# A change to a kernel

A Trainium2 kernel in Tile. Each change is traced through the code before it is run; then its result is given, and at the end why.

## The reference

~~~python
import numpy as np
def setup_inputs():
    B, N = 8, 2176
    return {
        "a": np.random.randn(B, N, N).astype(np.float32),
        "b": np.random.randn(B, N, N).astype(np.float32),
    }
def reference(a, b):
    prod = np.matmul(a, b)
    traces = np.diagonal(prod, axis1=1, axis2=2).sum(axis=-1)
    return traces.astype(np.float32)
import numpy as _np_drawn
_drawn = setup_inputs
def setup_inputs():
    _np_drawn.random.seed(228853995)
    return _drawn()
~~~

## The kernel

This version passes the check below.

~~~python
from contextlib import ExitStack
import concourse.bass as bass
import concourse.tile as tile
from concourse import mybir
from concourse.ordered_engine_set import OrderedEngineSet
from concourse._compat import with_exitstack
class Counted:
    def __init__(self, nc, name):
        self.sem, self.count = nc.alloc_semaphore(name), 0
    def by(self, ins, n=1):
        ins.then_inc(self.sem, n)
        self.count += n
        return self.count
@with_exitstack
def kernel_body(
    ctx: ExitStack,
    tc: tile.TileContext,
    a: bass.AP,
    b: bass.AP,
    out: bass.AP,
):
    nc = tc.nc
    P = 128
    BATCH, N, N2 = a.shape
    assert N == N2 and N % P == 0
    NT = N // P
    SIX, FIVE = 6, 5
    TWICE = 2 * SIX
    assert TWICE + FIVE == NT
    LAST = BATCH - 1
    FIRST = 2
    bf16 = mybir.dt.bfloat16
    f32 = mybir.dt.float32
    MUL, ADD = mybir.AluOpType.mult, mybir.AluOpType.add
    SLOTS = 3
    ON_TENSOR, TAKEN, CLOSE = 4, 5, 6
    SHARE = N - ON_TENSOR * P
    def sbuf(name, shape, dtype):
        return nc.alloc_sbuf_tensor(name, shape, dtype).ap()
    def psum(name, shape):
        return nc.alloc_psum_tensor(name, shape, f32).ap()
    at = sbuf("at", [P, NT, N], bf16)
    a_six = sbuf("a_six", [P, TWICE, N], bf16)
    rows_b = sbuf("rows_b", [P, NT, N], bf16)
    five, b_six = rows_b[:, 0:FIVE, :], rows_b[:, FIVE:, :]
    identity32 = sbuf("identity32", [P, P], f32)
    identity16 = sbuf("identity16", [P, P], bf16)
    ones = sbuf("ones", [P, 1], f32)
    sums = sbuf("sums", [P, TAKEN * BATCH], f32)
    late = sbuf("late", [P, 8], f32)
    diagonal = sbuf("diagonal", [P, P], bf16)
    result = sbuf("result", [P, BATCH], f32)
    slots = [psum(f"aT{k}", [P, 8, P]) for k in range(SLOTS)]
    trace_ps = psum("trace", [P, 4 * P])[:, 0:P]
    total = psum("total", [P, 4 * P])[0:1, 0:TAKEN * BATCH]
    groups = [(0, SIX, FIVE), (SIX * P, SIX, FIVE + SIX), (TWICE * P, FIVE, 0)]
    def tiles_of(rows, start, m):
        words = rows.bitcast(f32)
        dst = at[:, :, start:start + P * m].rearrange("q v (p r) -> q v p r", r=m)
        pairs, singles = [], []
        for first, bm, v in groups:
            if bm % 2 == 0:
                for t in range(bm // 2):
                    pairs.append((v + 2 * t, first // 2 + t, bm // 2))
            else:
                singles += [(v + r, first + r, bm) for r in range(bm)]
        for v, c0, step in pairs:
            yield (
                [(f32, r, words[:, r, c0:c0 + step * (P - 1) + 1:step]) for r in range(m)],
                dst[:, v:v + 2, :, :],
                lambda ps: ps[:, 0:m, :].bitcast(bf16).rearrange("q r (p s) -> q s p r", s=2),
            )
        each = 16 // m
        for at0 in range(0, len(singles), each):
            some = singles[at0:at0 + each]
            yield (
                [
                    (bf16, n * m + r, rows[:, r, c0:c0 + step * (P - 1) + 1:step])
                    for n, (_, c0, step) in enumerate(some) for r in range(m)
                ],
                dst[:, some[0][0]:some[0][0] + len(some), :, :],
                lambda ps, k=len(some): ps.bitcast(bf16).rearrange("q a b -> q (a b)")[
                    :, 0:k * m * P
                ].rearrange("q (n r p) -> q n p r", r=m, p=P),
            )
    six_tiles = [
        t for g in range(2)
        for t in tiles_of(a_six[:, g * SIX:(g + 1) * SIX, :], g * SIX * P, SIX)
    ]
    five_tiles = list(tiles_of(five, TWICE * P, FIVE))
    tiles = five_tiles + six_tiles
    EACH, HEAD = len(tiles), len(five_tiles)
    NECK = HEAD + len(six_tiles) // 2
    on_vector = [n for n in range(EACH) if n % 4 == 3]
    on_scalar = [n for n in range(EACH) if n not in on_vector]
    assert HEAD - 1 in on_vector and on_scalar[-1] == EACH - 1
    UPTO_HEAD = 1 + on_vector.index(HEAD - 1)
    def flat(t):
        return t.rearrange("p r k -> p (r k)")
    def six(src):
        return src[0:TWICE * P, :].rearrange("(g p r) k -> p g (r k)", g=2, r=SIX)
    def rows_of(src, start, m, r0, r1):
        return src[start:start + P * m, :].rearrange("(p r) k -> p (r k)", r=m)[:, r0 * N:r1 * N]
    by_twos = "p (g r) k -> p g (r k)"
    class Piece:
        def __init__(self, v0, v1, lo=0, hi=N):
            self.v0, self.v1, self.lo, self.hi = v0, v1, lo, hi
            start, m, base = next(g for g in groups if g[2] <= v0 < g[2] + g[1])
            r0, r1 = v0 - base, v1 - base
            assert r1 <= m and (v1 - v0 == 1 or (lo, hi) == (0, N))
            self.dst = flat(rows_b[:, v0:v1, :])[:, lo:hi + (v1 - v0 - 1) * N]
            src = b[LAST, start:start + P * m, :].rearrange("(p r) k -> p (r k)", r=m)
            self.src = src[:, r0 * N + lo:(r1 - 1) * N + hi]
    END = NT - 1
    pieces = [
        Piece(0, 5), Piece(5, 9), Piece(9, 11), Piece(11, 13), Piece(13, 14), Piece(14, 15),
        Piece(15, 16), Piece(END, NT, 6 * P, N), Piece(END, NT, 2 * P, 6 * P), Piece(END, NT, 0, 2 * P),
    ]
    whole = [piece for piece in pieces if piece.v1 < NT]
    long, middle, short = pieces[len(whole):]
    def counted(name):
        return Counted(nc, name)
    def semaphore(name):
        return nc.alloc_semaphore(name)
    d_a6, d_a5, d_b6, d_b5 = (counted(f"load_{x}") for x in ("a6", "a5", "b6", "b5"))
    d_a12, d_row = counted("load_a12"), counted("load_row")
    d_late = [counted(f"late{n}") for n in range(len(pieces))]
    zeros, ready, rounded = counted("zeros"), counted("ready"), counted("rounded")
    moved, clear = semaphore("moved"), semaphore("clear")
    for_scalar, for_vector = semaphore("for_scalar"), semaphore("for_vector")
    free = [semaphore(f"free{k}") for k in range(SLOTS)]
    uses = [len(range(k, EACH, SLOTS)) for k in range(SLOTS)]
    landed = semaphore("landed")
    scalar_done, vector_done = counted("scalar_done"), counted("vector_done")
    product, added = counted("product"), counted("added")
    parts, summed, resulted = counted("parts"), counted("summed"), counted("resulted")
    stored = counted("stored")
    gp, act, sp, dve, pe = nc.gpsimd, nc.scalar, nc.sync, nc.vector, nc.tensor
    words = flat(b_six[:, 0:2 * FIRST, :].bitcast(f32))
    def fetch(count, dst, src):
        count.by(gp.dma_start(out=dst, in_=src), 16)
    for r, issuer in enumerate((act, sp)):
        load = issuer.dma_start(
            out=words[:, r * N:(r + 1) * N], in_=rows_of(a[0], TWICE * P, FIVE, r, r + 1),
        )
        tc.no_tile_sem_insts.add(load.ins.name)
        d_row.by(load, 16)
    tc.close()
    tc.compile()
    fetch(d_a5, flat(five[:, FIRST:, :]), rows_of(a[0], TWICE * P, FIVE, FIRST, FIVE))
    fetch(d_a6, a_six.rearrange(by_twos, g=2), six(a[0]))
    for k in range(SLOTS):
        sp.sem_inc(free[k], 1 + uses[k])
    sp.sem_inc(clear)
    for n in range(BATCH):
        sp.wait_ge(d_a5.sem, 16 * (n + 1))
        if n == 0:
            sp.wait_ge(rounded.sem, 1)
        sp.sem_inc(moved)
        sp.wait_ge(d_a6.sem, 16 * (n + 1))
        sp.sem_inc(moved)
        if n == LAST:
            sp.wait_ge(d_a12.sem, 16)
        sp.sem_inc(moved)
    for k, piece in enumerate(whole):
        sp.wait_ge(d_late[k].sem, 16)
        sp.sem_inc(landed, piece.v1 - piece.v0)
    for n in range(BATCH):
        if n == 0:
            gp.wait_ge(zeros.sem, 2)
            for t in (identity32, identity16):
                ready.by(gp.affine_select(
                    out=t, in_=t, compare_op=mybir.AluOpType.not_equal, fill=1.0, base=0,
                    pattern=[[-1, P]], channel_multiplier=1,
                ))
        else:
            gp.wait_ge(product.sem, 2 * n - 1)
            fetch(d_a5, flat(five), rows_of(a[n], TWICE * P, FIVE, 0, FIVE))
            gp.wait_ge(scalar_done.sem, n)
            if n < LAST:
                fetch(d_a6, a_six.rearrange(by_twos, g=2), six(a[n]))
            else:
                for g, load in enumerate((d_a6, d_a12)):
                    fetch(
                        load, flat(a_six[:, g * SIX:(g + 1) * SIX, :]),
                        rows_of(a[n], g * SIX * P, SIX, 0, SIX),
                    )
        gp.wait_ge(for_vector, len(on_vector) * n + UPTO_HEAD)
        if n < LAST:
            fetch(d_b5, flat(five), rows_of(b[n], TWICE * P, FIVE, 0, FIVE))
            if n:
                gp.wait_ge(product.sem, 2 * n)
            fetch(d_b6, b_six.rearrange(by_twos, g=2), six(b[n]))
            continue
        for k, piece in enumerate(pieces):
            if k == 1:
                gp.wait_ge(product.sem, 2 * n)
            fetch(d_late[k], piece.dst, piece.src)
    act.wait_ge(d_row.sem, 16 * FIRST)
    rounded.by(act.copy(out=flat(five[:, 0:FIRST, :]), in_=words))
    with nc.Fori(0, BATCH, engines=OrderedEngineSet([act.engine])):
        act.wait_ge(clear, 1).then_inc(clear, -1)
        for k, t in enumerate(on_scalar):
            _, dst, view = tiles[t]
            act.wait_ge(for_scalar, 1 + k)
            ins = act.copy(out=dst, in_=view(slots[t % SLOTS]))
            ins.then_inc(free[t % SLOTS] if t != on_scalar[-1] else scalar_done.sem, 1)
        act.wait_ge(for_scalar, len(on_scalar)).then_inc(for_scalar, -len(on_scalar))
    ready.by(dve.memset(ones, 1.0))
    for t in (identity32, identity16):
        zeros.by(dve.memset(t, 0.0))
    zeros.by(dve.memset(diagonal, 0.0))
    dve.memset(sums, 0.0)
    def multiply_reduce(x, y, acc, out=None):
        return dve.tensor_tensor_reduce(
            out=x if out is None else out, in0=x, in1=y, scale=1.0, scalar=0.0,
            op0=MUL, op1=ADD, accum_out=acc,
        )
    once = nc.alloc_register(dve.engine, "once")
    dve.reg_mov(once, 1)
    with nc.Fori(
        0, dve.snap(once, min_val=1, max_val=BATCH), engines=OrderedEngineSet([dve.engine]),
        hint_back_edge=True,
    ):
        for n in range(BATCH):
            for k, t in enumerate(on_vector):
                _, dst, view = tiles[t]
                if k == 0 and n:
                    dve.wait_ge(product.sem, 2 * n).then_inc(clear, 1)
                dve.wait_ge(for_vector, len(on_vector) * n + k + 1)
                ins = dve.tensor_copy(out=dst, in_=view(slots[t % SLOTS]))
                if t != on_vector[-1]:
                    ins.then_inc(free[t % SLOTS], 1)
                else:
                    vector_done.by(ins)
            dve.wait_ge(vector_done.sem, n + 1).then_inc(free[on_vector[-1] % SLOTS], 1)
            dve.wait_ge(scalar_done.sem, n + 1).then_inc(free[on_scalar[-1] % SLOTS], 1)
            if n == LAST:
                continue
            for k, (load, t, v0) in enumerate(((d_b5, five, 0), (d_b6, b_six, FIVE))):
                dve.wait_ge(load.sem, 16 * (n + 1))
                product.by(multiply_reduce(
                    flat(at[:, v0:v0 + t.shape[1], :]), flat(t), sums[:, TAKEN * n + k:TAKEN * n + k + 1],
                ))
        taken = TAKEN * LAST
        for k, piece in enumerate(pieces):
            if piece is middle:
                continue
            if piece is whole[-1]:
                dve.wait_ge(parts.sem, k)
                parts.by(dve.reduce_sum(
                    out=sums[:, taken:taken + 1], in_=late[:, 0:k], axis=mybir.AxisListType.X,
                ))
            place = {whole[-1]: 1, long: 2, short: 3}.get(piece)
            acc = late[:, k:k + 1] if place is None else sums[:, taken + place:taken + place + 1]
            end = piece.hi if piece is short else N - CLOSE * P if piece is long else SHARE
            dve.wait_ge(d_late[k].sem, 16)
            x, y = (t[:, piece.v0:piece.v1, piece.lo:end] for t in (at, rows_b))
            parts.by(multiply_reduce(x, y, acc))
        dve.wait_ge(added.sem, 1)
        parts.by(multiply_reduce(identity32, trace_ps, sums[:, taken + 4:], out=diagonal))
        dve.wait_ge(summed.sem, 1)
        resulted.by(dve.reduce_sum(
            out=result[:1, :], in_=total.rearrange("o (b n) -> o b n", n=TAKEN),
            axis=mybir.AxisListType.X,
        ))
    alone = OrderedEngineSet([pe.engine])
    with nc.Fori(0, 2, engines=alone) as turn:
        fork = nc.cur_bb
        pe.br_eq(turn, 1, on_true="close", on_false="stream")
        with nc.body("close", valid_engines=alone):
            last = on_scalar[-1] % SLOTS
            pe.wait_ge(free[last], 1 + uses[last])
            pe.matmul(trace_ps, diagonal, diagonal, start=True, stop=False)
            x, y = flat(at), flat(rows_b)
            with nc.Fori(SHARE, SHARE + END * N, N, engines=alone) as first:
                pe.wait_ge(landed, 1).then_inc(landed, -1)
                for c in range(ON_TENSOR):
                    block = bass.ds(first + c * P, P)
                    pe.matmul(trace_ps, x[:, block], y[:, block], start=False, stop=False)
            for k, piece in enumerate(pieces):
                if piece in (long, middle):
                    pe.wait_ge(d_late[k].sem, 16)
                    for c in range(N - CLOSE * P if piece is long else piece.lo, piece.hi, P):
                        block = slice(END * N + c, END * N + c + P)
                        ins = pe.matmul(
                            trace_ps, x[:, block], y[:, block],
                            start=False, stop=piece is middle and c + P == piece.hi,
                        )
            added.by(ins)
            pe.br("meet")
        with nc.body("stream", valid_engines=alone):
            pe.wait_ge(ready.sem, 3)
            with nc.Fori(0, BATCH, engines=alone, hint_back_edge=True):
                for n, (moves, _, _) in enumerate(tiles):
                    use, k = divmod(n, SLOTS)
                    ps = slots[k]
                    if n == 0:
                        pe.wait_ge(moved, 1)
                    if use:
                        pe.wait_ge(free[k], 1 + use)
                    else:
                        pe.wait_ge(free[k], 1 + uses[k]).then_inc(free[k], -uses[k])
                    if n == HEAD:
                        pe.wait_ge(moved, 2)
                    elif n == NECK:
                        pe.wait_ge(moved, 3).then_inc(moved, -3)
                    for dtype, place, src in moves:
                        if dtype == f32:
                            last = pe.transpose(ps[:, place, :], src, identity32)
                        else:
                            ps16 = ps.bitcast(bf16).rearrange("q a b -> q (a b)")
                            last = pe.transpose(ps16[:, place * P:(place + 1) * P], src, identity16)
                    last.then_inc(for_vector if n in on_vector else for_scalar, 1)
            pe.br("meet")
        nc.switch_bb("meet", parent=fork)
    pe.wait_ge(parts.sem, len(whole) + 4)
    summed.by(pe.matmul(total, ones, sums, start=True, stop=True))
    sp.wait_ge(resulted.sem, 1)
    stored.by(sp.dma_start(
        out=out.rearrange("(a b) -> a b", a=1), in_=result[:1, :],
    ), 16)
    sp.wait_ge(stored.sem, 16)
_INS = ['a', 'b']
_OUTS = [((8,), 'float32')]
def kernel(**inputs):
    import numpy as _np
    import concourse.bacc as _bacc
    import concourse.tile as _tile
    from concourse import mybir as _mybir
    from concourse.bass_utils import run_bass_kernel_spmd as _run
    nc = _bacc.Bacc("TRN2", target_bir_lowering=False, num_devices=1)
    arrays, args = {}, []
    for name in _INS:
        a = _np.ascontiguousarray(inputs[name])
        if a.dtype.kind in "iu":
            a = a.astype(_np.int64)
        arrays[f"in_{name}_dram"] = a
        args.append(nc.dram_tensor(f"in_{name}_dram", a.shape, _mybir.dt.from_np(a.dtype), kind="ExternalInput").ap())
    for i, (shape, dtype) in enumerate(_OUTS):
        dt = _mybir.dt.from_np(_np.dtype(dtype))
        args.append(nc.dram_tensor(f"out_{i}_dram", shape, dt, kind="ExternalOutput").ap())
    with _tile.TileContext(nc) as tc:
        kernel_body(tc, *args)
    r = _run(nc, [arrays], core_ids=[0])
    got = tuple(r.results[0][f"out_{i}_dram"] for i in range(len(_OUTS)))
    return got[0]
~~~

## The check

Each version is built for the chip and then run in the instruction-level simulator with its race detector on. The run must end, and the outputs must be finite and agree with the reference within bounds. A version can fail by a data race, a semaphore race, a deadlock, NaN or inf, wrong values, a read of memory that it has not written, or a refusal by the build. The simulator fills memory that was never written with NaN and refuses most reads of bytes that still belong to an earlier tile. Tile gives a tile its slot at its first write; tiles of one tag take their slots in the order in which the code first writes them, while other ready work may be reordered; a deadlock over slots is found when the kernel is built.

## Change 1, to the kernel above

~~~diff
--- before.py
+++ after.py
@@ -123,6 +123,8 @@
     def semaphore(name):
         return nc.alloc_semaphore(name)
     d_a6, d_a5, d_b6, d_b5 = (counted(f"load_{x}") for x in ("a6", "a5", "b6", "b5"))
+    mark = sbuf("mark", [P, 16 * 120], bf16)
+    d_mark = counted("load_mark")
     d_a12, d_row = counted("load_a12"), counted("load_row")
     d_late = [counted(f"late{n}") for n in range(len(pieces))]
     zeros, ready, rounded = counted("zeros"), counted("ready"), counted("rounded")
@@ -191,6 +193,9 @@
             if n:
                 gp.wait_ge(product.sem, 2 * n)
             fetch(d_b6, b_six.rearrange(by_twos, g=2), six(b[n]))
+            if n == 0:
+                for k in range(1, 16):
+                    fetch(d_mark, mark[0:k, 8 * k * (k - 1):8 * k * (k + 1)], b[n, 0:k, 0:16 * k])
             continue
         for k, piece in enumerate(pieces):
             if k == 1:
~~~

### Trace

1. The hunks.
 - Hunk 1 adds SBUF tensor `mark`, `[P, 16 * 120]` bf16, and one counted semaphore `load_mark`.
 - Hunk 2 adds, at n == 0 only, after the `d_b6` fetch and before `continue`, fifteen Pool-queue DMAs for k = 1..15. They go from `b[0, 0:k, 0:16k]` to `mark[0:k, 8k(k-1):8k(k+1)]`, each adding 16 to `d_mark`. No PSUM bank, tag or existing semaphore is touched.

2. Space, in bytes per partition.
 - `at` is 17 * 2176 * 2 = 73984, `rows_b` is the same, and `a_six` is 12 * 2176 * 2 = 52224. Together they take 200192.
 - Small tensors: `identity32` 512, `identity16` 256, `ones` 4, `sums` 160, `late` 32, `diagonal` 256, `result` 32. That is 1252, or 1280 with `ones` padded to 32.
 - The old total is about 201472. `mark` adds 1920 * 2 = 3840, giving 205312.
 - The Trainium skill's SBUF page gives 224 KiB less 16 KiB of descriptor scratch, which is 212992. About 7680 bytes stay free.

3. Do the slices stay in bounds and match?
 - k = 1: columns 0:16, one partition, source `[1, 16]`.
 - k = 2: columns 16:48, source `[2, 32]`.
 - k = 8: columns 448:576, width 128, source `[8, 128]`.
 - k = 15: columns 1680:1920, width 240, source `[15, 240]`. 1920 equals 16 * 120 exactly.
 - Each slice starts where the previous one ends, since 8k(k+1) is the next start. The widths are 16k on both sides. No element is named twice, within a DMA or across DMAs.

4. Is the DMA form legal? The source is float32 DRAM and the destination bf16 SBUF, so it casts. `fetch` issues through `gp.dma_start`, and the DMA page of the Trainium skill allows a cast only from GpSimd. Dim 0 is the partition and the inner dimension is contiguous. Start bytes 16k(k-1) are even, so bf16 alignment holds. Descriptor counts are tiny: at most 15 rows per DMA, 120 rows in all, against whole-matrix loads already on that queue.

5. Can completion order hurt? The fifteen DMAs may land in any order and use fewer than 16 SDMA engines for data. They all share `d_mark`, where an intermediate value would be ambiguous. A search for a wait on `d_mark.sem` finds none; `d_mark` occurs only in its definition and in `fetch`. With no wait, no wait can be met by different increments. The final value is 15 * 16 = 240.

6. Does any reader or other writer touch `mark`? None does. Its allocation is separate from `rows_b`, `at` and `a_six`, so no alias arises. `b` is only ever read, so the read of `b[0]` next to the `d_b5` and `d_b6` reads is no conflict. Unread bytes of `mark` on partitions 15..127 stay unwritten harmlessly.

7. Does the shift on the Pool queue break a neighbour?
 - Before the addition: `gp.wait_ge(for_vector, ... UPTO_HEAD)`, `d_b5`, `d_b6`. After it comes n = 1: `gp.wait_ge(product.sem, 1)`, then `d_a5`.
 - `product` reaches 1 from the vector engine after `dve.wait_ge(load.sem, 16)` on `d_b5`, already issued before the new DMAs. Nothing in that chain needs `d_mark`, so no cycle arises.
 - At n = 1, `a_six` is refilled after `gp.wait_ge(scalar_done.sem, 1)`, and `d_b6` after `product` >= 2. Both guards are unchanged.
 - At n = 7 the branch `if n == 0` is not reached; the pieces wait on `for_vector`, then `product` >= 14, as before.

8. Did existing code lean on two Pool DMAs sharing rings in order? Each consumer waits for a full count: `16 * (n + 1)` on `d_a5`, `d_a6`, `d_b5` and `d_b6`, and 16 on `d_a12` and on each `d_late[k]`. The second `d_a5` is issued after `product` >= 1, when the first `d_a5` has long been consumed; the second `d_b6` after `product` >= 2. No two unfinished loads share one of those semaphores. A changed engine assignment therefore alters timing only.

9. What about the end of the program? `sp.wait_ge(stored.sem, 16)` does not wait on `d_mark.sem` itself. The new loads are issued in batch 0 with seven batches still to run, and their result feeds nothing, so even late arrival would not change `out`. The semaphore budget rises by one over some three dozen.

10. Weighing: no fault is found. The riskiest new access is the set of unwaited writes to `mark`. It is closed by the disjoint slice `8 * k * (k - 1):8 * k * (k + 1)` in a tensor nobody reads. A small doubt remains over a builder or simulator rule about DMAs never waited on. The forecast is a pass.

Verdict before the run: it passes the check (chance of passing: 90 in 100).

### Result

The version passed the check. It also gave the right result on a Trainium2 chip.

## Why change 1 passed

A near version failed with a data race:

~~~text
RaceCondition: Single-core race (core 0)
WRITE(mark) without proper synchronization with prior op WRITE(mark) that updates load_mark to 16, but this WRITE only waited on load_mark >= 0. Both are SDMA packets (numbered per (queue, engine) ring, over the whole run, in the order their producers registered them): prior is packets on SWDGE queue 0 (qPoolDynamic) engines 0,1,2,3,4,5,6,7,8,9,10,11,12,13,14,15 (#4 on engine 0); current is packets on SWDGE queue 0 (qPoolDynamic) engines 0,1 (#5 on engine 0): the two DMAs spray these bytes over their engines differently (or the simulator does not know which engine moves which byte of one of th [cut]
[cut]
~~~

From that version to this one:

~~~diff
--- before.py
+++ after.py
@@ -124,5 +124,5 @@
         return nc.alloc_semaphore(name)
     d_a6, d_a5, d_b6, d_b5 = (counted(f"load_{x}") for x in ("a6", "a5", "b6", "b5"))
-    mark = sbuf("mark", [P, 16 * 16], bf16)
+    mark = sbuf("mark", [P, 16 * 120], bf16)
     d_mark = counted("load_mark")
     d_a12, d_row = counted("load_a12"), counted("load_row")
@@ -196,5 +196,5 @@
             if n == 0:
                 for k in range(1, 16):
-                    fetch(d_mark, mark[0:k, 0:16 * k], b[n, 0:k, 0:16 * k])
+                    fetch(d_mark, mark[0:k, 8 * k * (k - 1):8 * k * (k + 1)], b[n, 0:k, 0:16 * k])
             continue
         for k, piece in enumerate(pieces):
~~~

The fifteen transfers share `d_mark`, and nothing waits on `d_mark.sem` between them, so nothing orders their writes. That is harmless only because no two of them name the same byte. `mark[0:k, 8 * k * (k - 1):8 * k * (k + 1)]` gives transfer k its own columns: 0:16, 16:48, up to 1680:1920, which fills `16 * 120` exactly. No line reads `mark`, and `b` is only read.

The near version wrote `mark[0:k, 0:16 * k]`, so every transfer rewrote partition 0, columns 0:16. Its message names two WRITEs of `mark`: a prior one that takes `load_mark` to 16, so k = 1, on engines 0 to 15, and a current one on engines 0 and 1, likely k = 2, which "only waited on load_mark >= 0". Being on the same Pool queue did not order them: a write after an earlier write is not ordered even within one ring, and here their bytes are also spread over the engines differently.

The rule comes from the message and the Trainium skill's DMA page: two DMAs through one queue are not ordered in their writes, and a wait on the full semaphore count orders them. The disjoint slices remove the need for that order.

The trace in hindsight. The forecast was right. Step 3 decided it with the disjoint columns, and step 5 added that no wait uses the shared semaphore.

One detail in step 5 is false: that the DMAs "use fewer than 16 SDMA engines for data". The message puts the prior k = 1 write on engines 0 to 15, which is 16; the likely k = 2 write is on 2. The conclusion does not depend on it.

The doubt left in step 10, about "DMAs never waited on", is settled for this kernel only: these fifteen loads, with no wait on `d_mark.sem`, were accepted. The chip run also gave the right result.

To carry over. When several DMAs are added on one queue with no wait between them, compute each destination slice and check that no two overlap; the shared queue and shared semaphore do not order their writes.
